# A change to a kernel

A Trainium2 kernel in Tile for eight cores. Each change is traced through the code before it is run; then its result is given, and at the end why.

## The inputs

From the reference program:

~~~python
D_MODEL = 1024
BATCH = 1
SEQ = 512
DEPTH = 1
HEAD_DIM = 64
A_Q_HEADS = 6
A_KV_HEADS = 2
A_GROUPS = A_Q_HEADS // A_KV_HEADS
B_Q_HEADS = 6
B_KV_HEADS = 2
B_GROUPS = B_Q_HEADS // B_KV_HEADS
M_HEADS = 4
N_MEM = 256
GRID_W = 64
Q_BLOCK = 128
WINDOW = 128
ROPE_THETA = 10000.0
N_BRANCHES = 3
N_EXPERTS = 32
TOP_K = 4
D_EXPERT = D_MODEL
SWIGLU_ALPHA = 1.702
SWIGLU_LIMIT = 7.0
MOE_BLOCK = 128
EPS = 1e-6
A_Q = A_Q_HEADS * HEAD_DIM
A_KV = A_KV_HEADS * HEAD_DIM
B_Q = B_Q_HEADS * HEAD_DIM
B_KV = B_KV_HEADS * HEAD_DIM
M_Q = M_HEADS * HEAD_DIM
GATE_W = N_BRANCHES * D_MODEL
IN_WIDTH = A_Q + 2 * A_KV + B_Q + 2 * B_KV + M_Q + GATE_W
kernel_name = "hybrid_gated_gqa_window_memory_moe_encoder"
_drawn_inputs = setup_float32
def setup_float32(seed: int = 0) -> dict:
    key = jax.random.key(0)
    ks = jax.random.split(key, 24)
    f32 = jnp.float32
    w = lambda k, shape, fan_in: jax.random.normal(k, shape, f32) * fan_in ** -0.5
    gain = lambda k, shape: 1.0 + 0.02 * jax.random.normal(k, shape, f32)
    small = lambda k, shape, sc: sc * jax.random.normal(k, shape, f32)
    L = DEPTH
    return {
        "x": jax.random.normal(ks[0], (BATCH, SEQ, D_MODEL), f32),
        "mem": jax.random.normal(ks[1], (BATCH, N_MEM, D_MODEL), f32),
        "norm_mix": gain(ks[2], (L, D_MODEL)),
        "w_in": w(ks[3], (L, D_MODEL, IN_WIDTH), D_MODEL),
        "q_norm_a": gain(ks[4], (L, HEAD_DIM)),
        "k_norm_a": gain(ks[5], (L, HEAD_DIM)),
        "sink_b": small(ks[6], (L, B_Q_HEADS), 0.5),
        "norm_mem": gain(ks[7], (L, D_MODEL)),
        "w_mem_kv": w(ks[8], (L, D_MODEL, 2 * M_Q), D_MODEL),
        "w_branch_a": w(ks[9], (L, A_Q, D_MODEL), A_Q),
        "w_branch_b": w(ks[10], (L, B_Q, D_MODEL), B_Q),
        "w_branch_m": w(ks[11], (L, M_Q, D_MODEL), M_Q),
        "w_out": w(ks[12], (L, D_MODEL, D_MODEL), D_MODEL),
        "norm_ffn": gain(ks[13], (L, D_MODEL)),
        "w_router": w(ks[14], (L, D_MODEL, N_EXPERTS), D_MODEL),
        "b_router": small(ks[15], (L, N_EXPERTS), 0.01),
        "w_gate_up": w(ks[16], (L, N_EXPERTS, D_MODEL, 2 * D_EXPERT), D_MODEL),
        "b_gate_up": small(ks[17], (L, N_EXPERTS, 2 * D_EXPERT), 0.02),
        "w_down": w(ks[18], (L, N_EXPERTS, D_EXPERT, D_MODEL), D_EXPERT),
        "b_down": small(ks[19], (L, N_EXPERTS, D_MODEL), 0.02),
        "norm_final": gain(ks[20], (D_MODEL,)),
    }
def setup_float32(seed=0):
    import zlib
    import numpy as np
    out = dict(_drawn_inputs(seed))
    spreads = {}
    factors = {'norm_mix': 3.018,
     'q_norm_a': 6.422,
     'k_norm_a': 7.023,
     'sink_b': 61.576,
     'norm_mem': 5.471,
     'b_gate_up': 18.361,
     'b_down': 21.312,
     'norm_final': 8.678,
     'norm_ffn': 4.428,
     'b_router': 6.634}
    for name, (base, spread) in spreads.items():
        noise = np.random.default_rng([zlib.crc32(name.encode()), seed]).standard_normal(out[name].shape)
        drawn = base * np.exp(spread * noise) if base else spread * noise
        out[name] = __import__('jax').numpy.asarray(drawn.astype(out[name].dtype))
    for name, factor in factors.items():
        out[name] = (out[name] * factor).astype(out[name].dtype)
    return out
def setup_inputs():
    return {k: jnp.asarray(v).astype(jnp.bfloat16) for k, v in setup_float32(0).items()}
~~~

## The kernel

This version passes the check below. Parts that the changes do not touch are left out, as marked.

~~~python
import numpy as np
import ml_dtypes
import concourse.bass as bass
from concourse import mybir
BF = mybir.dt.bfloat16
H16 = mybir.dt.float16
F32 = mybir.dt.float32
AF = mybir.ActivationFunctionType
OP = mybir.AluOpType
AX = mybir.AxisListType
GROUPS = [list(range(8))]
EPS = 1e-6
C = 104
def input_shard_spec():
    c8 = ("core_a", "core_b", "hbm")
    return {
        "x": (None, c8, None),
        "w_gate_up": (None, c8, None, None),
        "b_gate_up": (None, c8, None),
        "w_down": (None, c8, None, None),
        "b_down": (None, c8, None),
    }
def _tables():
    s = np.arange(512)
    rows, cols = s // 64, s % 64
    def tab(pos, d):
        inv = np.float32(10000.0) ** (-np.arange(0, d, 2, dtype=np.float32) / np.float32(d))
        ang = pos.astype(np.float32)[:, None] * inv[None, :].astype(np.float32)
        c, sn = np.cos(ang), np.sin(ang)
        return np.concatenate([c, c], 1), np.concatenate([-sn, sn], 1)
# ... lines 31 to 40 left out
    ident = np.eye(128, dtype=np.float32)
# ... lines 42 to 49 left out
    iota = np.tile(np.arange(128, dtype=np.float32), (128, 1))
    e2 = ((p[:, None] % 64) == (p[None, :] % 64)).astype(np.float32)
    h1 = np.concatenate([ident, e2], 1).astype(np.float16)
    h2 = np.concatenate([tri, iota, sel.reshape(128, 18)], 1).astype(np.float16)
    return rope, win, h1, h2
def kernel(tc, ins, outs):
    nc = tc.nc
# ... lines 57 to 65 left out
    def order(b, a, sync=False):
        cls = mybir.DependencyClass.Sync if sync else mybir.DependencyClass.NoSync
        raw = lambda v: v if isinstance(v, mybir.Instruction) else v.ins
        tc.add_manual_dep(raw(b), raw(a).name,
                          mybir.DependencyInfo(cls, mybir.DependencyReason.DATA), reason="order")
    def last_ins():
        return nc.cur_bb.bb.instructions[-1]
    bulk_log = []
    DEPTH = 4
    def bulk(out, in_, free=False):
        ins_ = nc.sync.dma_start(out=out, in_=in_)
        if not free and len(bulk_log) >= DEPTH:
            order(ins_, bulk_log[-DEPTH], sync=True)
        bulk_log.append(ins_)
        return ins_
    with tc.sbuf_pool(name="wp", bufs=10) as wp, tc.sbuf_pool(name="cst", bufs=1) as cp, \
            tc.psum_pool(name="ps", bufs=8) as pp:
        ta_cm = tc.sbuf_pool(name="ta", bufs=1)
        tp = ta_cm.__enter__()
        ap = tp
        def bank(shape, dt=F32):
            return pp.tile(shape, dt, name="bk", tag="bk")
        def wtile():
            return wp.tile([128, 4096], BF, name="w", tag="w")
        warm = cp.tile([128, 1], F32, name="warm")
        nc.vector.memset(warm[:], 0.0)
        x2 = cp.tile([128, 512], BF, name="x2")
        nc.sync.dma_start(out=x2[0:64, :], in_=x[:, 0:512])
        nc.scalar.dma_start(out=x2[64:128, :], in_=x[:, 512:1024])
        h1 = cp.tile([128, 256], H16, name="h1")
        nc.sync.dma_start(out=h1[:], in_=h1_d[:, :])
        ident, e2 = h1[:, 0:128], h1[:, 128:256]
        gmix = ap.tile([128, 512], BF, name="gmix")
        for h in range(2):
            nc.scalar.dma_start(out=gmix[h * 64:(h + 1) * 64, :],
                                in_=ins["norm_mix"][0][h * 512:(h + 1) * 512].unsqueeze(0).broadcast_to([64, 512]))
        wkv_t = wtile()
        wkv = wkv_t[:].rearrange("p (k c) -> p k c", k=8)
        for k4 in range(2):
# ... lines 105 to 108 left out
        rp = ap.tile([128, 128], F32, name="rp")
        nc.sync.dma_start(out=rp[:], in_=rope_d[bass.ds(pid_sp, 1)].rearrange("a p f -> (a p) f"))
        gq = ap.tile([128, 2, 64], BF, name="gq")
        nc.gpsimd.dma_start(out=gq[0:64, 0, :], in_=ins["q_norm_a"][0].unsqueeze(0).broadcast_to([64, 64]))
        nc.gpsimd.dma_start(out=gq[0:64, 1, :], in_=ins["k_norm_a"][0].unsqueeze(0).broadcast_to([64, 64]))
        h2c = cp.tile([128, 274], H16, name="h2c")
        nc.sync.dma_start(out=h2c[:], in_=h2_d[:, :])
        tri, iota, sel = h2c[:, 0:128], h2c[:, 128:256], h2c[:, 256:274]
        wq_t = [wtile() for _ in range(2)]
        wq = [t[:].rearrange("p (k c) -> p k c", k=4) for t in wq_t]
        for (t, a, b) in ((0, 0, 4), (1, 0, 2), (1, 2, 4)):
# ... lines 120 to 123 left out
        win = ap.tile([128, 512], BF, name="win")
# ... lines 125 to 127 left out
        grow = ap.tile([16, 128], BF, name="grow")
        nc.sync.dma_start(out=grow[0:8, :], in_=ins["norm_mem"][0].rearrange("(k p) -> k p", p=128))
        nc.sync.dma_start(out=grow[8:16, :], in_=ins["norm_ffn"][0].rearrange("(k p) -> k p", p=128))
        snk = ap.tile([128, 6], BF, name="snk")
        nc.sync.dma_start(out=snk[:], in_=ins["sink_b"][0].unsqueeze(0).broadcast_to([128, 6]))
        mem = ap.tile([128, 2, 1024], BF, name="mem", tag="m4", bufs=2)
        nc.sync.dma_start(out=mem[:], in_=ins["mem"][0].rearrange("(c p) d -> p c d", p=128))
        wms = ap.tile([128, 8, 64], BF, name="wms")
        nc.sync.dma_start(out=wms[:], in_=ins["w_mem_kv"][0][:, bass.ds(pid_sp * 64, 64)].rearrange("(k p) c -> p k c", p=128))
        wg_t = wtile()
        wg = wg_t[:, 0:3072].rearrange("p (k c) -> p k c", k=8)
        for j in range(2):
            bulk(wg[:, j * 4:j * 4 + 4, :], w_in[j * 512:(j + 1) * 512, bass.ds(pid_sp * 384 + 1536, 384)]
                 .rearrange("(k p) c -> p k c", p=128))
        wb = [wtile() for _ in range(2)]
        wb4 = [t[:].rearrange("p (i n) -> p i n", i=4) for t in wb]
        bulk(wb4[0][:, 3, :], ins["w_branch_m"][0][0:128, :])
# ... lines 145 to 150 left out
        wr = ap.tile([128, 8, 32], BF, name="wr")
        nc.sync.dma_start(out=wr[:], in_=ins["w_router"][0].rearrange("(k p) c -> p k c", p=128))
        wo = [wtile() for _ in range(2)]
        for j in range(4):
            bulk(wo[j // 2][:, (j % 2) * 2048:(j % 2 + 1) * 2048].rearrange("p (k c) -> p k c", k=2),
                 ins["w_out"][0][j * 256:(j + 1) * 256, :].rearrange("(k p) c -> p k c", p=128))
        gffn = cp.tile([128, 512], BF, name="gffn")
        gfin = cp.tile([128, 512], BF, name="gfin")
        for t, v in ((gffn, ins["norm_ffn"][0]), (gfin, ins["norm_final"])):
            for h in range(2):
                nc.sync.dma_start(out=t[h * 64:(h + 1) * 64, :],
                                  in_=v[h * 512:(h + 1) * 512].unsqueeze(0).broadcast_to([64, 512]))
        br = cp.tile([128, 32], BF, name="br")
        nc.sync.dma_start(out=br[:], in_=ins["b_router"][0].unsqueeze(0).broadcast_to([128, 32]))
        bgr = cp.tile([64, 128], BF, name="bgr")
        nc.sync.dma_start(out=bgr[:], in_=ins["b_gate_up"][0].rearrange("e (c f) -> (e c) f", f=128))
        ys = cp.tile([128, 4, 1024], H16, name="ys", tag="big8", bufs=4)
        nc.gpsimd.dma_start(out=ys[C:C + 1].rearrange("p e c -> p (e c)"),
                            in_=ins["b_down"][0].rearrange("(o e) c -> o (e c)", o=1))
        def load_gu(e, q):
            t = wtile()
            src = ins["w_gate_up"][0, e].rearrange("(k p) c -> p k c", p=128)
            for hh in range(4):
                bulk(t[:, hh * 1024:(hh + 1) * 1024].rearrange("p (k c) -> p k c", k=2),
                     src[:, hh * 2:(hh + 1) * 2, q * 512:(q + 1) * 512])
            return t[:].rearrange("p (k c) -> p k c", k=8)
        def load_dn(e, q):
            t = wtile()
            src = ins["w_down"][0, e].rearrange("(k p) c -> p k c", p=128)
            for hh in range(4):
                bulk(t[:, hh * 1024:(hh + 1) * 1024].rearrange("p (k c) -> p k c", k=1),
                     src[:, q * 4 + hh:q * 4 + hh + 1, :])
            return t[:].rearrange("p (k c) -> p k c", k=4)
        hT_all = cp.tile([128, 8, 512], H16, name="hT_all", tag="big8", bufs=4)
        h2a = cp.tile([128, 8, 512], H16, name="h2a", tag="big8", bufs=4)
        kv = ap.tile([128, 8, 256], H16, name="kv")
        gT = ap.tile([128, 8, 192], H16, name="gT")
        Ga = cp.tile([128, 8, 32], H16, name="Ga")
        kmv = ap.tile([128, 8, 128], H16, name="kmv")
        cc_cm = tc.collective(replica_groups=GROUPS, shared_outs=[kv[:], hT_all[:], gT[:], h2a[:], Ga[:], kmv[:]], sems=6)
        cc = cc_cm.__enter__()
        sent = []
        def exchange(i, dst, src, **how):
            cc.remote_dma_broadcast_einops(dst, src, remote_sem=cc.sems[i], **how)
            sent.append(last_ins())
            cc.wait_inc(cc.sems[i], 16, acquire=[dst])
        ET = mybir.EngineType
        ms_cm = tc.manual_schedule(engines={ET.PE, ET.Activation, ET.DVE, ET.Pool})
        ms_cm.__enter__()
        zz = cp.tile([128, 128], BF, name="zz")
# ... lines 201 to 203 left out
        def keep_warm(n, src):
            bw = bank([128, 4, 128])
            for _ in range(n):
                nc.tensor.matmul(bw[:], src[:, 0:128], src[:, 0:128].unsqueeze(1).broadcast_to([128, 4, 128]), start=True, stop=True)
        mhalf = cp.tile([128, 1], F32, name="mhalf")
        nc.vector.memset(mhalf[:], -0.5)
        expo = cp.tile([128, 1], F32, name="expo")
        nc.vector.memset(expo[0:64], -0.5)
        nc.vector.memset(expo[64:128], 0.0)
        m2 = cp.tile([128, 128], F32, name="m2")
        nc.vector.tensor_scalar(out=m2[:], in0=e2, scalar1=1.0 / 1024, scalar2=None, op0=OP.mult)
        identb = ap.tile([128, 128], BF, name="identb")
        nc.vector.tensor_copy(identb[:], ident)
        ones = cp.tile([128, 128], H16, name="ones")
        nc.gpsimd.memset(ones[:], 1.0)
        ident32 = cp.tile([128, 128], F32, name="ident32")
        nc.gpsimd.tensor_copy(ident32[:], ident)
        gsw = ap.tile([128, 2, 64], BF, name="gsw")
        nc.gpsimd.memset(gsw[64:128], 1.0)
        gv, gw = (t[0:64].rearrange("p s (a b c) -> p (s a) b c", a=2, b=2) for t in (gq, gsw))
        for b in range(2):
            nc.gpsimd.tensor_copy(gw[:, :, b, :], gv[:, :, 1 - b, :])
        ct = ap.tile([128, 2, 64], F32, name="ct")
        st = ap.tile([128, 2, 64], F32, name="st")
        def rstd_half(src, name, warm_n=0):
            junk = tp.tile([128, 512], BF, name="junk", tag="junk")
            ss = tp.tile([128, 1], F32, name="ss_" + name)
            nc.scalar.activation(junk[:], src, AF.Square, accum_out=ss[:])
            pm = bank([128, 1])
            nc.tensor.matmul(pm[:], m2[:], ss[:], start=True, stop=True)
            r = tp.tile([128, 1], F32, name="r_" + name)
            nc.vector.tensor_scalar(out=ss[:], in0=pm[:], scalar1=EPS, scalar2=None, op0=OP.add)
            nc.gpsimd.tensor_tensor(out=r[:], in0=ss[:], in1=mhalf[:], op=OP.pow)
            return r
        keep_warm(8, zz[:])
        r1 = rstd_half(x2[:], "x")
        keep_warm(5, zz[:])
        h16 = tp.tile([128, 512], H16, name="h16")
        nc.vector.scalar_tensor_tensor(out=h16[:], in0=x2[:], scalar=r1[:], in1=gmix[:], op0=OP.mult, op1=OP.mult)
        nc.gpsimd.tensor_tensor(out=ct[:], in0=rp[:, 0:64].unsqueeze(1).broadcast_to([128, 2, 64]), in1=gq[:], op=OP.mult)
        nc.gpsimd.tensor_tensor(out=st[:], in0=rp[:, 64:128].unsqueeze(1).broadcast_to([128, 2, 64]), in1=gsw[:], op=OP.mult)
        ph = bank([128, 4, 128], H16)
        for c in range(4):
            nc.tensor.transpose(ph[:, c, :], h16[:, c * 128:(c + 1) * 128], ident)
        hT = ap.tile([128, 8, 64], H16, name="hT")
        nc.vector.tensor_copy(hT[:].rearrange("p (h c) t -> p c h t", h=2), ph[:].rearrange("p c (h t) -> p c h t", h=2))
        def swapped(ap2, heads, a):
            return ap2.rearrange("p (h b c) -> p h b c", h=heads * a, b=2)
        def rope_parts(pz, pzs, nh, gi, name):
            def scratch(nm):
                if nh == 6:
                    return tp.tile([128, 512], F32, name=nm + name, tag="scr2", bufs=4)[:, 0:384].rearrange("p (h d) -> p h d", h=6)
                return tp.tile([128, nh, 64], F32, name=nm + name)[:]
            sq, t1, t2 = scratch("sq"), scratch("t1"), scratch("t2")
            bc = lambda t: t[:, gi, :].unsqueeze(1).broadcast_to([128, nh, 64])
            hd = lambda p: p.rearrange("p (h d) -> p h d", d=64)
            nc.scalar.activation(sq.rearrange("p h d -> p (h d)"), pz, AF.Square, scale=0.125)
            nc.vector.tensor_tensor(out=t2, in0=hd(pzs), in1=bc(st), op=OP.mult)
            return sq, t1, t2, lambda: nc.vector.tensor_tensor(out=t1, in0=hd(pz), in1=bc(ct), op=OP.mult)
        bkv = bank([128, 512])
        bks = bank([128, 128])
        for k in range(8):
            l = hT[:, k, :]
            for b in range(2):
                o = slice(b * 64, b * 64 + 64)
                nc.tensor.matmul(bkv[o, 0:256], l, wkv[:, k, b * 256:(b + 1) * 256], start=(k == 0), stop=(k == 7))
            for s in range(2):
                for b in range(2):
                    o = slice(b * 64, b * 64 + 64)
                    ov = swapped(bks[o, :], 2, 2 - b)
                    wv = swapped(wkv[:, k, b * 256:b * 256 + 128], 2, 2 - b)
                    nc.tensor.matmul(ov[:, :, s, :], l, wv[:, :, 1 - s, :], start=(k == 0 and s == 0),
                                     stop=(k == 7 and s == 1), skip_group_check=True)
        pay = ap.tile([128, 256], H16, name="pay")
        k16 = tp.tile([128, 2, 64], H16, name="k16")
        sqk, t1k, t2k, mul1k = rope_parts(bkv[:, 0:128], bks[:], 2, 1, "k")
        nc.scalar.copy(pay[:, 128:256], bkv[:, 128:256])
        ssk = tp.tile([128, 2], F32, name="ssk")
        nc.vector.tensor_reduce(out=ssk[:], in_=sqk, axis=AX.X, op=OP.add)
        nc.vector.tensor_scalar(out=ssk[:], in0=ssk[:], scalar1=EPS, scalar2=None, op0=OP.add)
        fack = tp.tile([128, 2], F32, name="fack")
        nc.gpsimd.tensor_tensor(out=fack[:], in0=ssk[:], in1=expo[:].broadcast_to([128, 2]), op=OP.pow)
        mul1k()
        nc.vector.tensor_tensor(out=t1k, in0=t1k, in1=t2k, op=OP.add)
        nc.vector.tensor_tensor(out=k16[:], in0=t1k, in1=fack[:].unsqueeze(2).broadcast_to([128, 2, 64]), op=OP.mult)
        bq = bank([128, 512])
        bqs = bank([128, 384])
        def q_proj(k):
            l = hT[:, k, :]
            w = wq[k // 4][:, k % 4, :]
            for s in range(2):
                for b in range(2):
                    o = slice(b * 64, b * 64 + 64)
                    ov = swapped(bqs[o, :], 6, 2 - b)
                    wv = swapped(w[:, b * 384:(b + 1) * 384], 6, 2 - b)
# ... lines 299 to 310 left out
        g16 = tp.tile([16, 128], H16, name="g16")
        pgt_ = bank([128, 16], H16)
        gcol = tp.tile([128, 16], F32, name="gcol")
# ... lines 314 to 320 left out
        q16 = tp.tile([128, 6, 64], H16, name="q16")
# ... lines 322 to 325 left out
        qm16 = tp.tile([128, 128], H16, name="qm16")
        nc.scalar.copy(qm16[:], bq[:, 384:512])
        ssq = tp.tile([64, 6], F32, name="ssq")
        nc.vector.tensor_reduce(out=ssq[:], in_=sqq[0:64], axis=AX.X, op=OP.add)
        nc.vector.tensor_scalar(out=ssq[:], in0=ssq[:], scalar1=EPS, scalar2=None, op0=OP.add)
        fq = tp.tile([64, 6], F32, name="fq")
# ... lines 332 to 337 left out
        qT = tp.tile([128, 2, 192], H16, name="qT")
        nc.vector.tensor_copy(qT[:].rearrange("p b (i t) -> p i b t", i=3), pq[:, 0:3].rearrange("p i (b t) -> p i b t", b=2))
        qmT = tp.tile([128, 128], H16, name="qmT")
        nc.scalar.copy(qmT[:], pq[:, 3])
        memT = tp.tile([128, 8, 256], BF, name="memT", tag="m4", bufs=2)
        ms = tp.tile([128, 2], F32, name="ms")
# ... lines 344 to 356 left out
        fs6 = tp.tile([128, 3, 6], F32, name="fs6")
        nc.vector.scalar_tensor_tensor(out=fs6[:], in0=pf[:].unsqueeze(1).broadcast_to([128, 3, 6]), scalar=128.0,
                                       in1=sel.rearrange("p (a b) -> p a b", a=3), op0=OP.mult, op1=OP.mult)
        fs = tp.tile([128, 3], F32, name="fs")
# ... lines 361 to 364 left out
        wmg = tp.tile([128, 8, 64], H16, name="wmg")
        snk3 = cp.tile([128, 3], F32, name="snk3")
        tsel = tp.tile([128, 3, 6], F32, name="tsel")
# ... lines 368 to 393 left out
        def sm_a(key, ps_s, ncol, sink, fac=None):
            m = tp.tile([128, 1], F32, name="m", tag="m", bufs=6)
            nc.vector.tensor_reduce(out=m[:], in_=ps_s, axis=AX.X, op=OP.max)
            nb = tp.tile([128, 1], F32, name="nb", tag="nb", bufs=6)
            sm = tp.tile([128, 1], F32, name="sm", tag="sm", bufs=6)
            P = tp.tile([128, ncol], H16, name="P", tag="P%d" % ncol, bufs=3 if ncol == 512 else 2)
# ... lines 400 to 408 left out
            if sink is not None:
                es = tp.tile([128, 1], F32, name="es", tag="es", bufs=3)
                nc.scalar.activation(es[:], sink, AF.Exp, bias=nb[:])
            sc[key] = (P, sm, es)
        def sm_b(key, ncol):
            P, sm, es = sc[key]
            if es is not None:
                nc.vector.tensor_tensor(out=sm[:], in0=sm[:], in1=es[:], op=OP.add)
            rc = tp.tile([128, 1], F32, name="rc", tag="rc", bufs=4)
            nc.vector.reciprocal(rc[:], sm[:])
            Pn = tp.tile([128, ncol], H16, name="Pn", tag="Pn%d" % ncol, bufs=3 if ncol == 512 else 2)
            nc.vector.tensor_scalar(out=Pn[:], in0=P[:], scalar1=rc[:], scalar2=None, op0=OP.mult)
            sc[key] = Pn
        oT = tp.tile([128, 8, 64], H16, name="oT")
        PT = [tp.tile([128, 8, 128], H16, name="PT%d" % T, tag="scr2", bufs=4) for T in range(3)]
        def pt_tile(T):
            pt = bank([128, 8, 128], H16)
            for R in range(8):
                for bi in range(2):
                    nc.tensor.transpose(pt[bi * 64:(bi + 1) * 64, R, :], sc["P", T, bi][:, R * 64:(R + 1) * 64], ident)
            return pt
        def pt_copy(T, pt):
            nc.vector.tensor_copy(PT[T][:, 0:4, :], pt[:, 0:4, :])
            nc.scalar.copy(PT[T][:, 4:8, :], pt[:, 4:8, :])
        gs = ap.tile([128, 8, 192], H16, name="gs")
        def gates(i):
            pz = bank([128, 8, 64])
            for k in range(8):
                nc.tensor.matmul(pz[:], wg[:, k, i * 128:(i + 1) * 128], hT_all[:, :, k * 64:(k + 1) * 64],
                                 start=(k == 0), stop=(k == 7))
            return pz
        def gates_act(i, pz):
            nc.scalar.activation(gs[:, :, i * 64:(i + 1) * 64], pz[:], AF.Tanh, scale=0.5)
        def A_(T, bi):
            sm_a(("P", T, bi), sc[T, bi][:], 512, snk3[:, T:T + 1] if bi == 1 else None, fs[:, T:T + 1] if bi == 0 else None)
        def B_(T, bi):
            sm_b(("P", T, bi), 512)
# ... lines 446 to 449 left out
        mr = tp.tile([128, 2], F32, name="mr")
# ... lines 451 to 466 left out
        pay2 = ap.tile([128, 2, 64], H16, name="pay2")
# ... lines 468 to 486 left out
        kmT = tp.tile([128, 2, 256], H16, name="kmT")
# ... lines 488 to 508 left out
        def pv_one(T, osl, qsl, g):
            og = slice(g * 64, g * 64 + 64)
            for R in range(8):
                for bi in range(2):
                    kr = slice(bi * 64, bi * 64 + 64)
                    nc.tensor.matmul(po[bi][og, osl], kv[kr, R, 128 + g * 64:128 + (g + 1) * 64], PT[T][kr, R, qsl],
                                     start=(R == 0), stop=(R == 7))
        pv_one(0, slice(0, 128), slice(0, 128), 0)
        pv_one(1, slice(0, 128), slice(0, 128), 1)
        for g in range(2):
            pv_one(2, slice(128, 192), slice(g * 64, g * 64 + 64), g)
        ptm = bank([128, 4, 128], H16)
        for j in range(2):
            for c in range(2):
                nc.tensor.transpose(ptm[:, j * 2 + c, :], sc["P", "m", j][:, c * 128:(c + 1) * 128], ident)
        for bi in range(2):
            eng = (nc.vector.tensor_copy, nc.scalar.copy)[bi]
            eng(oT[:, 3 * bi:3 * bi + 3, :], po[bi][:].rearrange("p (i t) -> p i t", i=3))
        PTm = tp.tile([128, 4, 128], H16, name="PTm")
        nc.vector.tensor_copy(PTm[:], ptm[:])
        mT = tp.tile([128, 8, 64], H16, name="mT")
        mm_ = [tp.tile([128, 8, 64], H16, name="mm%d" % b) for b in range(3)]
        pbr = [bank([128, 8, 64]) for _ in range(3)]
        def branch(b, ks):
            for R in range(8):
                for i, k in enumerate(ks):
                    nc.tensor.matmul(pbr[b][:, R, :], wbr[k][:, R * 128:(R + 1) * 128], oT[:, k, :],
                                     start=(i == 0), stop=(i == len(ks) - 1))
        def gate_mul(b, Rs):
            nc.vector.scalar_tensor_tensor(out=mm_[b][:, Rs], in0=g24[:, b * 8 + Rs.start:b * 8 + Rs.stop, :], scalar=1.0,
                                           in1=pbr[b][:, Rs], op0=OP.add, op1=OP.mult)
        branch(0, (0, 1, 2))
        gate_mul(0, slice(0, 8))
        pom = bank([128, 2, 64])
        for j in range(2):
            for c in range(2):
                for hp in range(2):
                    r = slice(hp * 64, hp * 64 + 64)
                    nc.tensor.matmul(pom[r, j, :], kmv[:, 4 + 2 * j + hp, c * 64:(c + 1) * 64],
                                     PTm[:, j * 2 + c, hp * 64:(hp + 1) * 64], start=(c == 0), stop=(c == 1))
        nc.scalar.copy(oT[:, 6:8, :], pom[:])
        branch(1, (3, 4, 5))
        gate_mul(1, slice(0, 8))
        branch(2, (6, 7))
        nc.vector.tensor_tensor(out=mm_[0][:], in0=mm_[0][:], in1=mm_[1][:], op=OP.add)
        keep_warm(6, zz[:])
        pxo = bank([128, 512])
        for hh in range(2):
            Rs = slice(hh * 4, hh * 4 + 4)
            gate_mul(2, Rs)
            nc.vector.tensor_tensor(out=mT[:, Rs], in0=mm_[0][:, Rs], in1=mm_[2][:, Rs], op=OP.add)
            for R in range(hh * 4, hh * 4 + 4):
                for h in range(2):
                    nc.tensor.matmul(pxo[h * 64:(h + 1) * 64, :], mT[:, R, :],
                                     wo[R // 4][:, (R % 4) * 1024 + h * 512:(R % 4) * 1024 + (h + 1) * 512],
                                     start=(R == 0), stop=(R == 7))
        xn = cp.tile([128, 512], F32, name="xn")
        nc.vector.scalar_tensor_tensor(out=xn[:], in0=pxo[:], scalar=0.5, in1=x2[:], op0=OP.mult, op1=OP.add)
        wr32 = ap.tile([128, 8, 32], F32, name="wr32")
        nc.gpsimd.tensor_tensor(out=wr32[:], in0=wr[:], in1=gcol[:, 8:16].unsqueeze(2).broadcast_to([128, 8, 32]), op=OP.mult)
        bgT = cp.tile([128, 64], F32, name="bgT")
        bgf = tp.tile([64, 128], H16, name="bgf")
        nc.gpsimd.tensor_copy(bgf[:], bgr[:])
        p2 = bank([128, 4, 128])
        for c in range(4):
            nc.tensor.transpose(p2[:, c, :], xn[:, c * 128:(c + 1) * 128], ident32[:])
        r2 = rstd_half(xn[:], "x2")
        xnT = tp.tile([128, 4, 128], F32, name="xnT", tag="scr2", bufs=4)
        nc.scalar.copy(xnT[:, 0:2], p2[:, 0:2])
        nc.vector.tensor_copy(xnT[:, 2:4], p2[:, 2:4])
        h2s = ap.tile([128, 512], H16, name="h2s")
# ... lines 580 to 585 left out
        lg = tp.tile([128, 32], F32, name="lg")
        nc.vector.scalar_tensor_tensor(out=lg[:], in0=pl[:], scalar=r2[:], in1=br[:], op0=OP.mult, op1=OP.add)
        v8 = tp.tile([128, 8], F32, name="v8")
        nc.vector.max(out=v8[:], in_=lg[:])
        nv = tp.tile([128, 1], F32, name="nv")
        nc.vector.tensor_scalar(out=nv[:], in0=v8[:, 0:1], scalar1=-1.0, scalar2=None, op0=OP.mult)
        ex = tp.tile([128, 32], F32, name="ex")
        nc.scalar.activation(ex[:], lg[:], AF.Exp, bias=nv[:])
        gsum = tp.tile([128, 1], F32, name="gsum")
        eg = tp.tile([128, 32], F32, name="eg")
        nc.vector.scalar_tensor_tensor(out=eg[:], in0=lg[:], scalar=v8[:, 3:4], in1=ex[:], op0=OP.is_ge, op1=OP.mult,
                                       accum_out=gsum[:])
        rg = tp.tile([128, 1], F32, name="rg")
        nc.vector.reciprocal(rg[:], gsum[:])
        G = ap.tile([128, 32], H16, name="G")
# ... lines 601 to 604 left out
        psb = bank([128, 64], H16)
        nc.tensor.transpose(psb[:], bgf[:], ident[0:64, 0:64])
        nc.scalar.copy(bgT[:], psb[:])
        keep_warm(14, h2s[:])
        ms_cm.__exit__(None, None, None)
        ta_cm.__exit__(None, None, None)
        tm_cm = tc.sbuf_pool(name="tm", bufs=1, reuse_waits="tile")
        tp = tm_cm.__enter__()
        Gl = cp.tile([128, 8, 4], H16, name="Gl")
        nc.vector.tensor_copy(Gl[:], Ga[:, :, bass.ds(pid_dve * 4, 4)])
        mk = cp.tile([128, 8, 4], H16, name="mk")
        nc.vector.tensor_scalar(out=mk[:], in0=Gl[:], scalar1=0.0, scalar2=None, op0=OP.is_gt)
        pp_ = bank([128, 8, 4])
        nc.tensor.matmul(pp_[:], tri[0:64, :], mk[0:64], start=True, stop=False, skip_group_check=True)
        for R in range(7):
            nc.tensor.matmul(pp_[:, R + 1:8, :], ones[0:64, :], mk[0:64, R:R + 1, :].broadcast_to([64, 7 - R, 4]),
                             start=False, stop=(R == 6), skip_group_check=True)
        pen = tp.tile([128, 8, 4], F32, name="pen")
        nc.vector.tensor_scalar(out=pen[:], in0=mk[:], scalar1=-4096.0, scalar2=4096.0, op0=OP.mult, op1=OP.add)
        pos = cp.tile([128, 8, 4], F32, name="pos")
        nc.vector.tensor_tensor(out=pos[:], in0=pp_[:], in1=pen[:], op=OP.add)
        ST = cp.tile([128, 4, 512], H16, name="ST")
        Ss, Sgs = [None] * 4, [None] * 4
        def select(e):
            S = tp.tile([128, 8, C], H16, name="S", tag="S", bufs=2)
            for hh in range(2 if e == 0 else 1):
                Rs = slice(hh * 4, hh * 4 + 4) if e == 0 else slice(0, 8)
                n = Rs.stop - Rs.start
                nc.vector.tensor_tensor(out=S[:, Rs], in0=iota[:, 0:C].unsqueeze(1).broadcast_to([128, n, C]),
                                        in1=pos[:, Rs, e:e + 1].broadcast_to([128, n, C]), op=OP.is_equal)
            Sg = tp.tile([64, 8, C + 2], H16, name="Sg", tag="Sg", bufs=2)
            nc.gpsimd.tensor_tensor(out=Sg[:, :, 0:C], in0=S[0:64], in1=Gl[0:64, :, e:e + 1].broadcast_to([64, 8, C]), op=OP.mult)
            nc.gpsimd.tensor_copy(Sg[:, :, C:C + 1], Gl[0:64, :, e:e + 1])
            Ss[e], Sgs[e] = S, Sg
        def gather(e):
            S = Ss[e]
            pg = [bank([128, 4, C]) for _ in range(2)]
            for c in range(4):
                for R in range(8):
                    for h in range(2):
                        r = slice(h * 64, h * 64 + 64)
                        nc.tensor.matmul(pg[h][:, c, :], h2a[r, R, c * 128:(c + 1) * 128], S[r, R, :],
                                         start=(R == 0), stop=(R == 7))
            xs = tp.tile([128, 8, C], H16, name="xs", tag="xs", bufs=2)
            nc.vector.tensor_copy(xs[:, 0:4], pg[0][:])
            nc.scalar.copy(xs[:, 4:8], pg[1][:])
            return xs
        def slot_side(e):
            pst = bank([128, 8, 64], H16)
            for R in range(8):
                nc.tensor.transpose(pst[0:C + 1, R, :], Sgs[e][:, R, 0:C + 1], ident[0:64, 0:64])
            nc.scalar.copy(ST[0:C + 1, e, :], pst[0:C + 1].rearrange("p r t -> p (r t)"))
        def gate_up(e, xs):
            act = tp.tile([128, 8, C], H16, name="act", tag="act", bufs=2)
            for hf in range(2):
                wgq = load_gu(e, hf)
                wlq = load_gu(e, 2 + hf)
                pgt = bank([128, 4, C])
                plt = bank([128, 4, C])
                for wt, pt in ((wgq, pgt), (wlq, plt)):
                    for f in range(4):
                        for k in range(8):
                            nc.tensor.matmul(pt[:, f, :], wt[:, k, f * 128:(f + 1) * 128], xs[:, k, :],
                                             start=(k == 0), stop=(k == 7))
                gt = tp.tile([128, 4, C], H16, name="gt", tag="gt", bufs=2)
                lt = tp.tile([128, 4, C], H16, name="lt", tag="lt", bufs=2)
                th = tp.tile([128, 4, C], H16, name="th", tag="th", bufs=2)
                for f in range(4):
                    bg = bgT[:, e * 16 + hf * 4 + f:e * 16 + hf * 4 + f + 1]
                    nc.vector.tensor_scalar(out=gt[:, f], in0=pgt[:, f], scalar1=bg, scalar2=7.0, op0=OP.add, op1=OP.min)
                nc.scalar.activation(th[:], gt[:], AF.Tanh, scale=0.851)
                for f in range(4):
                    bl = bgT[:, e * 16 + 8 + hf * 4 + f:e * 16 + 8 + hf * 4 + f + 1]
                    nc.vector.tensor_scalar(out=lt[:, f], in0=plt[:, f], scalar1=bl, scalar2=7.0, op0=OP.add, op1=OP.min)
                nc.vector.tensor_scalar(out=lt[:], in0=lt[:], scalar1=-7.0, scalar2=1.0, op0=OP.max, op1=OP.add)
                nc.vector.tensor_tensor(out=lt[:], in0=lt[:], in1=gt[:], op=OP.mult)
                nc.vector.scalar_tensor_tensor(out=act[:, hf * 4:hf * 4 + 4].rearrange("p a b -> p (a b)"),
                                               in0=th[:].rearrange("p a b -> p (a b)"), scalar=1.0,
                                               in1=lt[:].rearrange("p a b -> p (a b)"), op0=OP.add, op1=OP.mult)
            return act
        def down(e, act):
            wdq = [load_dn(e, 0), load_dn(e, 1)]
            pd = [bank([128, 512]) for _ in range(2)]
            for f in range(8):
                for h in range(2):
                    nc.tensor.matmul(pd[h][0:C], act[:, f, :], wdq[f // 4][:, f % 4, h * 512:(h + 1) * 512],
                                     start=(f == 0), stop=(f == 7))
            for h in range(2):
                nc.scalar.activation(ys[0:C, e, h * 512:(h + 1) * 512], pd[h][0:C], AF.Copy, scale=0.5)
        yp = None
        def partial_combine():
            for R in range(8):
                pc = bank([128, 512])
                for j in range(3):
                    for h in range(2):
                        nc.tensor.matmul(pc[h * 64:(h + 1) * 64, :], ST[0:C + 1, j, R * 64:(R + 1) * 64],
                                         ys[0:C + 1, j, h * 512:(h + 1) * 512], start=(j == 0), stop=(j == 2))
                dst, srcv = yp[:, :, R, :], pc[:].rearrange("p (a f) -> p a f", a=2)
                if R % 2 == 0:
                    nc.vector.tensor_copy(dst, srcv)
                else:
                    nc.scalar.copy(dst, srcv)
        select(0)
        xs = gather(0)
        for e in range(3):
            act = gate_up(e, xs)
            slot_side(e)
            select(e + 1)
            xs = gather(e + 1)
            down(e, act)
        yp = cp.tile([128, 2, 8, 256], H16, name="yp", tag="big8", bufs=4)
        slot_side(3)
        partial_combine()
        act = gate_up(3, xs)
        yr = [cp.tile([128, 8, 256], H16, name="yr%d" % a) for a in range(2)]
        fa = [cp.tile([128, 8, 256], BF, name="fa%d" % a) for a in range(2)]
        with tc.collective(replica_groups=GROUPS, shared_outs=[t[:] for t in yr + fa], sems=4) as cc:
            x3 = tp.tile([128, 512], F32, name="x3")
            ss3 = tp.tile([128, 2], F32, name="ss3")
            for a in range(2):
                wd = wtile()
                wd4 = wd[:].rearrange("p (k h f) -> p k h f", k=8, h=2)
                srcd = ins["w_down"][0, 3].rearrange("(k p) c -> p k c", p=128)
                for kk in range(2):
                    for h in range(2):
                        bulk(wd4[:, kk * 4:kk * 4 + 4, h],
                             srcd[:, kk * 4:kk * 4 + 4, h * 512 + a * 256:h * 512 + (a + 1) * 256])
                pd = bank([128, 2, 256])
                for f in range(8):
                    nc.tensor.matmul(pd[0:C], act[:, f, :], wd4[:, f], start=(f == 0), stop=(f == 7))
                ysv = ys[0:C, 3].rearrange("p (h a f) -> p a h f", h=2, a=2)[:, a]
                nc.scalar.activation(ysv[:, 0], pd[0:C, 0], AF.Copy, scale=0.5)
                nc.vector.tensor_scalar(out=ysv[:, 1], in0=pd[0:C, 1], scalar1=0.5, scalar2=None, op0=OP.mult)
                for R in range(0, 8, 2):
                    pc = bank([128, 2, 256])
                    for i in range(2):
                        for h in range(2):
                            nc.tensor.matmul(pc[h * 64:(h + 1) * 64, i, :], ST[0:C + 1, 3, (R + i) * 64:(R + i + 1) * 64],
                                             ys[0:C + 1, 3, h * 512 + a * 256:h * 512 + (a + 1) * 256],
                                             start=(i == 0), stop=False, skip_group_check=True)
                    if R % 4 == 0:
                        nc.vector.tensor_tensor(out=yp[:, a, R:R + 2, :], in0=pc[:], in1=yp[:, a, R:R + 2, :], op=OP.add)
                    else:
                        nc.tensor.matmul(pc[:].rearrange("p a b -> p (a b)"), ident,
                                         yp[:, a, R:R + 2, :].rearrange("p a b -> p (a b)"), start=False, stop=True,
                                         skip_group_check=True)
                        nc.scalar.copy(yp[:, a, R:R + 2, :], pc[:])
                cc.remote_dma_broadcast_einops(yr[a][:], yp[:, a], remote_sem=cc.sems[a], rearrange="R p S f -> S p R f")
                cc.wait_inc(cc.sems[a], 16, acquire=[yr[a][:]])
            for a in range(2):
                psum = bank([128, 256])
                for R in range(8):
                    nc.tensor.matmul(psum[:], ident, yr[a][:, R, :], start=(R == 0), stop=(R == 7))
                asl = slice(a * 256, (a + 1) * 256)
                nc.vector.tensor_tensor(out=x3[:, asl], in0=psum[:], in1=xn[:, asl], op=OP.add)
                junk = tp.tile([128, 256], BF, name="junk3", tag="junk3", bufs=2)
                nc.scalar.activation(junk[:], x3[:, asl], AF.Square, accum_out=ss3[:, a:a + 1])
# ... lines 762 to 764 left out
            r3 = tp.tile([128, 1], F32, name="r3")
            nc.vector.tensor_scalar(out=r3[:], in0=pm[:], scalar1=EPS, scalar2=None, op0=OP.add)
            nc.gpsimd.tensor_tensor(out=r3[:], in0=r3[:], in1=mhalf[:], op=OP.pow)
            fo = tp.tile([128, 512], BF, name="fo")
            ov = outs[0][0].rearrange("(r t) (h c) -> h t r c", t=64, h=2)
            for a in range(2):
                asl = slice(a * 256, (a + 1) * 256)
                nc.vector.scalar_tensor_tensor(out=fo[:, asl], in0=x3[:, asl], scalar=r3[:], in1=gfin[:, asl],
                                               op0=OP.mult, op1=OP.mult)
                cc.remote_dma_broadcast_einops(fa[a][:], fo[:, asl], remote_sem=cc.sems[2 + a], repeat="R p f -> S p R f")
                cc.wait_inc(cc.sems[2 + a], 16, acquire=[fa[a][:]])
                for h in range(2):
                    eng = nc.sync if h == 0 else nc.scalar
                    eng.dma_start(out=ov[h][:, :, asl], in_=fa[a][h * 64:(h + 1) * 64])
        tm_cm.__exit__(None, None, None)
~~~

## The check

Each version is built for the chip and then run in the instruction-level simulator with its race detector on. The run must end, and the outputs must be finite and agree with the reference within bounds. A version can fail by a data race, a semaphore race, a deadlock, NaN or inf, wrong values, a read of memory that it has not written, or a refusal by the build. The simulator fills memory that was never written with NaN and refuses most reads of bytes that still belong to an earlier tile. Tile gives a tile its slot at its first write; tiles of one tag take their slots in the order in which the code first writes them, while other ready work may be reordered; a deadlock over slots is found when the kernel is built. The race detector takes semaphore waits and drains, with what follows from them, as order. Queue order serves between TensorE's matmuls and transposes, except in the row-tile case below; on another engine it does not order a compute instruction's write after an earlier compute instruction's read, whatever the distance. It also counts as data races, when nothing orders them, two engines on one PSUM bank and 32-partition quadrant, reads included; two matmuls from different row tiles of one tiling mode into one bank and quadrant; and two Pool instructions in which different Q7 cores both read or both write the same 16 partitions, the cores being counted from each operand's start partition. A wait on an engine's compute instruction covers its earlier compute instructions. Most reads of SBUF or PSUM bytes last written under another tensor's name are refused, padding included.

## Change 1, to the kernel above

~~~diff
--- before.py
+++ after.py
@@ -623,21 +623,37 @@
         nc.vector.tensor_scalar(out=pen[:], in0=mk[:], scalar1=-4096.0, scalar2=4096.0, op0=OP.mult, op1=OP.add)
         pos = cp.tile([128, 8, 4], F32, name="pos")
         nc.vector.tensor_tensor(out=pos[:], in0=pp_[:], in1=pen[:], op=OP.add)
+        pcnt = bank([128, 8, 4])
+        nc.tensor.matmul(pcnt[0:1], ones[0:64, 0:1], mk[0:64], start=True, stop=True)
+        cnt = tp.tile([1, 4], F32, name="cnt")
+        nc.vector.tensor_reduce(out=cnt[:], in_=pcnt[0:1].rearrange("p r e -> p e r"), axis=AX.X, op=OP.add)
+        nr = tp.tile([1, 5], F32, name="nr")
+        nc.vector.tensor_scalar(out=nr[:, 0:4], in0=cnt[:], scalar1=float(C), scalar2=None, op0=OP.is_gt)
+        for j in range(2, 512 // C + 1):
+            nc.vector.scalar_tensor_tensor(out=nr[:, 0:4], in0=cnt[:], scalar=float(j * C), in1=nr[:, 0:4], op0=OP.is_gt, op1=OP.add)
+        nc.vector.tensor_reduce(out=nr[:, 4:5], in_=nr[:, 0:4], axis=AX.X, op=OP.max)
+        nri = cp.tile([1, 5], mybir.dt.int32, name="nri")
+        nc.vector.tensor_copy(nri[:], nr[:])
+        ENG = [ET.PE, ET.Activation, ET.DVE, ET.Pool, ET.SP]
+        n_more = nc.values_load(nri[0:1, 4:5], engines=ENG, min_val=0, max_val=512 // C)
         ST = cp.tile([128, 4, 512], H16, name="ST")
         Ss, Sgs = [None] * 4, [None] * 4
-        def select(e):
+        def select_slots(e, posv, parts):
             S = tp.tile([128, 8, C], H16, name="S", tag="S", bufs=2)
-            for hh in range(2 if e == 0 else 1):
-                Rs = slice(hh * 4, hh * 4 + 4) if e == 0 else slice(0, 8)
-                n = Rs.stop - Rs.start
+            n = 8 // parts
+            for hh in range(parts):
+                Rs = slice(hh * n, hh * n + n)
                 nc.vector.tensor_tensor(out=S[:, Rs], in0=iota[:, 0:C].unsqueeze(1).broadcast_to([128, n, C]),
-                                        in1=pos[:, Rs, e:e + 1].broadcast_to([128, n, C]), op=OP.is_equal)
+                                        in1=posv[:, Rs].broadcast_to([128, n, C]), op=OP.is_equal)
             Sg = tp.tile([64, 8, C + 2], H16, name="Sg", tag="Sg", bufs=2)
             nc.gpsimd.tensor_tensor(out=Sg[:, :, 0:C], in0=S[0:64], in1=Gl[0:64, :, e:e + 1].broadcast_to([64, 8, C]), op=OP.mult)
-            nc.gpsimd.tensor_copy(Sg[:, :, C:C + 1], Gl[0:64, :, e:e + 1])
-            Ss[e], Sgs[e] = S, Sg
+            return S, Sg
+        def select(e):
+            Ss[e], Sgs[e] = select_slots(e, pos[:, :, e:e + 1], 2 if e == 0 else 1)
+            nc.gpsimd.tensor_copy(Sgs[e][:, :, C:C + 1], Gl[0:64, :, e:e + 1])
         def gather(e):
-            S = Ss[e]
+            return gather_slots(Ss[e])
+        def gather_slots(S):
             pg = [bank([128, 4, C]) for _ in range(2)]
             for c in range(4):
                 for R in range(8):
@@ -683,6 +699,8 @@
                                                in1=lt[:].rearrange("p a b -> p (a b)"), op0=OP.add, op1=OP.mult)
             return act
         def down(e, act):
+            down_slots(e, act, ys[0:C, e])
+        def down_slots(e, act, dst):
             wdq = [load_dn(e, 0), load_dn(e, 1)]
             pd = [bank([128, 512]) for _ in range(2)]
             for f in range(8):
@@ -690,7 +708,7 @@
                     nc.tensor.matmul(pd[h][0:C], act[:, f, :], wdq[f // 4][:, f % 4, h * 512:(h + 1) * 512],
                                      start=(f == 0), stop=(f == 7))
             for h in range(2):
-                nc.scalar.activation(ys[0:C, e, h * 512:(h + 1) * 512], pd[h][0:C], AF.Copy, scale=0.5)
+                nc.scalar.activation(dst[:, h * 512:(h + 1) * 512], pd[h][0:C], AF.Copy, scale=0.5)
         yp = None
         def partial_combine():
             for R in range(8):
@@ -715,6 +733,30 @@
         yp = cp.tile([128, 2, 8, 256], H16, name="yp", tag="big8", bufs=4)
         slot_side(3)
         partial_combine()
+        with tc.If(n_more > 0):
+            for e in range(4):
+                pos2 = tp.tile([128, 8, 1], F32, name="pos2", tag="pos2")
+                nc.vector.tensor_copy(pos2[:], pos[:, :, e:e + 1])
+                rounds = nc.values_load(nri[0:1, e:e + 1], engines=ENG, min_val=0, max_val=512 // C)
+                with tc.For_i(0, rounds, 1):
+                    nc.vector.tensor_scalar(out=pos2[:], in0=pos2[:], scalar1=-float(C), scalar2=None, op0=OP.add)
+                    S, Sg = select_slots(e, pos2[:], 1)
+                    xs2 = gather_slots(S)
+                    act2 = gate_up(e, xs2)
+                    pst = bank([128, 8, 64], H16)
+                    for R in range(8):
+                        nc.tensor.transpose(pst[0:C, R, :], Sg[:, R, 0:C], ident[0:64, 0:64])
+                    ST2 = tp.tile([128, 512], H16, name="ST2", tag="ST2")
+                    nc.scalar.copy(ST2[0:C], pst[0:C].rearrange("p r t -> p (r t)"))
+                    ys2 = tp.tile([128, 1024], H16, name="ys2", tag="ys2")
+                    down_slots(e, act2, ys2[0:C])
+                    for R in range(8):
+                        pc = bank([128, 512])
+                        for h in range(2):
+                            nc.tensor.matmul(pc[h * 64:(h + 1) * 64, :], ST2[0:C, R * 64:(R + 1) * 64],
+                                             ys2[0:C, h * 512:(h + 1) * 512], start=True, stop=True)
+                        dst = yp[:, :, R, :]
+                        nc.vector.tensor_tensor(out=dst, in0=pc[:].rearrange("p (a f) -> p a f", a=2), in1=dst, op=OP.add)
         act = gate_up(3, xs)
         yr = [cp.tile([128, 8, 256], H16, name="yr%d" % a) for a in range(2)]
         fa = [cp.tile([128, 8, 256], BF, name="fa%d" % a) for a in range(2)]
~~~

### Trace

1. The hunks, in order.
 - After `pos`: a bank `pcnt` (tag "bk"), tiles `cnt` [1,4], `nr` [1,5] in `tm`, `nri` [1,5] int32 in `cst`, and a register value `n_more` on five engines.
 - `select` becomes `select_slots(e, posv, parts)` plus a thin wrapper. Tags "S" and "Sg" are unchanged.
 - `gather` becomes a wrapper over `gather_slots(S)`, tag "xs", two banks.
 - `down` becomes a wrapper over `down_slots(e, act, dst)`, with destination `dst[:, ...]`.
 - After `partial_combine()`: `tc.If(n_more > 0)` with four experts, each with a `For_i` of `rounds` trips. It uses `pos2`, tags S, Sg, xs, act, gt, lt, th, w, bk, new `ST2` and `ys2`, and adds into `yp`.

2. Count matmul. `nc.tensor.matmul(pcnt[0:1], ones[0:64, 0:1], mk[0:64], start=True, stop=True)` has K=64, M=1, N=32, float16 inputs and an fp32 output on one partition. `ones` is fully written by `nc.gpsimd.memset(ones[:], 1.0)`, and `mk` by its `is_gt`. The result has 128 bytes of one bank. Does it share a bank with `pp_`? Both are live tiles of tag "bk" with 8 slots, so they hold different banks. Closed.

3. The reduction reads `pcnt[0:1]` as "p e r", axis X, giving four counts in `cnt`, fp32, with one PSUM input. Only partition 0 is read, and the matmul wrote all 32 columns there. `nr[:, 0:4]` is written before the `scalar_tensor_tensor` reads it as in1. The loop runs `range(2, 5)`, since 512//104 = 4, so j = 2, 3, 4. For a count of 104, `is_gt 104` is 0. For 105 it is 1, for 209 it is 2, and for 512 (thresholds 104, 208, 312, 416) it is 4. The extra trips needed for 512 are ceil(512/104) − 1 = 4. Column 4 is the maximum and is written before `tensor_copy(nri[:], nr[:])` reads all five. Values 0 to 4 convert exactly and stay within `max_val=4`. The 4-byte copy goes to SBUF, so it is legal.

4. Register loads. `nri` is in `cst`, written once, and later read by `values_load` on PE, Activation, DVE, Pool and SP. Are those all the engines that issue inside the conditional? The body uses `nc.tensor`, `nc.scalar`, `nc.vector`, `nc.gpsimd`, and DMA through `bulk` on `nc.sync`. All five hold the value. `ET` is bound earlier in `kernel`.

5. `select(e)`. For e = 0, parts = 2 gives n = 4, with slices 0:4 and 4:8. Otherwise parts = 1 gives n = 8 and slice 0:8. These are the same instructions as before. `posv[:, Rs]` is [128, n, 1], broadcast to C. The copy into column C now follows in the wrapper and writes the same bytes before `slot_side` transposes `0:C + 1`. In the new loop column C is not written; is it read? `Sg[:, R, 0:C]` stops before it. Closed.

6. `down_slots(e, act, ys[0:C, e])`: the old index `ys[0:C, e, h*512:...]` equals `dst[:, h*512:...]` with dst [104, 1024]. The bias row C of `ys` remains untouched.

7. Positions in the loop. `pos2` is copied from `pos`, whose 128 partitions are all written. Trip 1 subtracts 104, so slots 104..207 become 0..103. Trip 4 has subtracted 416 and reaches 416..519. An unrouted token has at least 4096 − 416 = 3680, which matches no iota value. A token already served becomes negative and matches none. `pos2[:]` is updated in place inside the loop, outside any tile allocated by the loop, so it carries across trips; the back edge is a full barrier by default.

8. Loop dataflow for one trip. `S` is written whole, and `Sg[:, :, 0:C]` is written from it. `gather_slots` reads `h2a`, which must still own its bytes. Printed "big8" tiles are `ys`, `hT_all`, `h2a`, `yp`: four tiles for four slots, so `yp` does not evict `h2a`. `pst[0:C]` is written by eight transposes [64,104] to [104,64], and `ST2[0:C]` from it. `ys2[0:C]` gets both 512-column halves. The last matmuls read `ST2[0:C]` and `ys2[0:C]` only, so no unwritten row 104 to 127 is read. The h halves go to column strips 0–63 and 64–127 of `pc`, different quadrants, each one start/stop group. DVE then adds `pc` into `yp[:, :, R, :]`, which `partial_combine` wrote for all eight R. One PSUM input and one SBUF input: legal.

9. Is the bias counted twice? The main path adds it through row C with the complete gate column. The extra trips carry only rows 0:C, so the bias counts once. For e = 3 the addition lands in `yp` before its own main part is added later, which commutes.

10. Slots across the conditional. `xs` from `gather(3)` is read after the conditional by `gate_up(3, xs)`, so it holds one of two "xs" slots throughout. Each traced body makes one `xs2`, four in total. Could the second `xs2` need the slot of `xs`? Slots are taken from a free pool at first write; `xs2` of one expert is finished within its body, so the other slot frees each time. Strict rotation would instead deadlock at the second body, but free-slot allocation does not. S and Sg of e = 3 are consumed by `gather(3)` and `slot_side(3)` beforehand. Weights need 4 + 2 tiles per body from 10. `pos2`, `ST2` and `ys2` each have one slot, used serially. At most a few of eight banks are live at a time.

11. `bulk` ordering. `order(ins_, bulk_log[-DEPTH], sync=True)` now links the first four loads in a body to loads before it, and the first four loads after the conditional to loads inside the last body, which may never run. Could such a wait never be met? The edges go through Tile, which generates the waits and treats the block as a discrete unit. The printed code does not show how an edge by name into another block is lowered. It remains the largest doubt, but no printed line makes it fail.

12. Collectives and memory. The second collective opens after the conditional. Cores may make different trip counts, but no exchange is inside the loop, and `yr` is received only within the later collective, so skew only delays. SBUF growth is about 3 KiB in `tm` (ST2 1 KiB, ys2 2 KiB) and a few dozen bytes in `cst`. `tm` replaces the much fuller `ta`.

13. Values when the condition is false: all main-path arithmetic is as before. When true, tokens beyond 104 are added, closer to the reference.

14. Weighing. No certain data, shape or initialization fault was found. The riskiest new access is the read of `h2a` and the late use of `xs` across the conditional, closed by `tag="big8", bufs=4` with four printed tiles and by free-slot allocation. The remaining risk is a deadlock or refusal from the manual edges of `bulk` crossing block boundaries. The forecast is that the version passes.

Verdict before the run: it passes the check (chance of passing: 60 in 100).

### Result

The version deadlocked.

~~~text
concourse.bass_interp.DeadlockException: Deadlock detected!
Tile xs_2179 (needed by I-2079, BassTileConditionalBlock from kernel.py::736) is waiting for a slot of tag 'xs' (without tag= or offset=, a tile's tag is its name) of pool 'tm' (bufs=2); only 1 of that tag's slots is held (by xs_1971), but this control-flow block can't start until as many are free as its body uses.
If the tiles on a line above must be live at the same time, raise bufs= for their tag or give some of them another tag.
Core 0, ins I-3518, InstDMACopy from kernel.py::76 deadlocked waiting for instruction I-3460, InstDMACopy from kernel.py::76 to complete in instruction I-3518
Core 0, ins I-3518, InstDMACopy from kernel.py::76 deadlocked waiting for instruction I-3101, InstDMACopy from kernel.py::76 to start in instruction I-3518
Core 0, ins I-3520, InstDMACopy from kernel.py::76 deadlocked waiting for instruction I-3462, InstDMACopy from concourse/ke
~~~

## Trying a fix

The message says that the conditional block I-2079 wants `xs_2179` of tag 'xs' (bufs=2) while `xs_1971` holds one slot. `xs_1971` is the result of `gather(3)`, which `gate_up(3, xs)` reads only after the block. The four `gather_slots(S)` calls inside take the same tag, and the block must find free, before it starts, every slot that its body uses, evidently both. Step 10 assumed slot by slot admission. The call `xs2 = gather_slots(S)` set this off. The cut DMA lines (I-3518 on I-3460) look like loads queued behind the block. A repair can keep the held tile out of the body's tag. A third 'xs' slot might also be claimed by the body, so a separate tag is surer. No other printed tag has a tile held across the block and also tiles first written within it.

~~~diff
--- before.py
+++ after.py
@@ -654,5 +654,5 @@
         def gather(e):
             return gather_slots(Ss[e])
-        def gather_slots(S):
+        def gather_slots(S, tag="xs", bufs=2):
             pg = [bank([128, 4, C]) for _ in range(2)]
             for c in range(4):
@@ -662,5 +662,5 @@
                         nc.tensor.matmul(pg[h][:, c, :], h2a[r, R, c * 128:(c + 1) * 128], S[r, R, :],
                                          start=(R == 0), stop=(R == 7))
-            xs = tp.tile([128, 8, C], H16, name="xs", tag="xs", bufs=2)
+            xs = tp.tile([128, 8, C], H16, name="xs", tag=tag, bufs=bufs)
             nc.vector.tensor_copy(xs[:, 0:4], pg[0][:])
             nc.scalar.copy(xs[:, 4:8], pg[1][:])
@@ -742,5 +742,5 @@
                     nc.vector.tensor_scalar(out=pos2[:], in0=pos2[:], scalar1=-float(C), scalar2=None, op0=OP.add)
                     S, Sg = select_slots(e, pos2[:], 1)
-                    xs2 = gather_slots(S)
+                    xs2 = gather_slots(S, "xs2", 1)
                     act2 = gate_up(e, xs2)
                     pst = bank([128, 8, 64], H16)
~~~

Tag 'xs2' is used only inside the block, so its one slot is free when the block starts, and the four bodies use it one after another, as they do `ST2`. It adds 8 * 104 * 2 = 1664 bytes per partition to `tm`, which should fit. The main risk is a second fault hidden so far: the `bulk` edges that cross the block's border, or the register loads inside it. Chance of passing: 66 in 100.

The patched version passed the check.

The run confirms that a separate tag alone closes the fault for the check, with the `bulk` edges untouched; the patched version was not run on a chip. It adds no order to the main path. It gives up 1664 bytes per partition and a second buffer for `xs2`. Raising `bufs` of 'xs' is another place to mend, untested, as is the body's exact demand.

## Why change 1 failed

The deciding rule is in the message: a conditional block starts only when as many slots of a tag are free as its body uses. Before the change no block stood between `gather(3)` and `act = gate_up(3, xs)`, so each 'xs' tile could wait for its own slot and two were enough.

The held slot comes free only after expert 3's matmuls, and these need the weights from `load_gu`. By `order(ins_, bulk_log[-DEPTH], sync=True)` the first four loads after the conditional follow loads traced inside it. These loads also fill tiles of tag `w`, which the body uses, and the tiles of one tag are first written in code order. So the reader of the held tile likely waits on the block, while the block waits for that tile's slot. The passing run kept both of these ties, so they are no deadlock by themselves; giving the body its own tag breaks the cycle on the slot side.

On a chip. The build stops while the instructions are being ordered, so no program exists and nothing reaches a chip.

The trace in hindsight. Step 10 went wrong. It found that `xs` "holds one of two "xs" slots throughout", then closed with "the other slot frees each time". It assumed, unchecked, that slots are claimed one by one inside the conditional. The test was whether the whole body's demand fits beside a slot held across it. Its weight count, "4 + 2 tiles per body from 10", also stopped at one body and did not ask what is held across the block; but no tile of `w` is held across it, and that tag caused no failure.

Step 11 named the `bulk` edges as the largest doubt, asking whether a wait on a load that may not run could be met. The patched version keeps those edges and passes, so they are harmless by themselves in this check. What the step did not ask is what they hold back: the loads on which the release of `xs` depends. Step 14 repeated the free-slot closing, which is the part that the run refuted.

To carry over. When a Tile conditional is put between a tile's write and its last read, count per tag the slots the whole block uses against those held across it. Slots are not tiles: the passing version puts the four `xs2` tiles through one slot in turn. Also check whether manual edges such as `bulk`'s, or a tag that the block shares with later code, make the later reader wait on the block.
